# A change to a kernel

A Trainium2 kernel in raw Bass. Each change is traced through the code before it is run; then its result is given, and at the end why.

## The inputs

From the reference program:

~~~python
D_MODEL = 2048
BATCH = 1
SEQ = 256
DEPTH = 1
ATTN_WIDTH = D_MODEL // 2
ATTN_HEAD_DIM = 128
N_ATTN_HEADS = ATTN_WIDTH // ATTN_HEAD_DIM
SSM_WIDTH = D_MODEL - ATTN_WIDTH
SSM_HEAD_DIM = 64
N_SSM_HEADS = SSM_WIDTH // SSM_HEAD_DIM
N_SSM_GROUPS = 2
SSM_HEADS_PER_GROUP = N_SSM_HEADS // N_SSM_GROUPS
D_STATE = 128
SSM_CONV = 4
SSM_CHUNK = 256
SSM_CONV_CH = SSM_WIDTH + 2 * N_SSM_GROUPS * D_STATE
MOBA_BLOCK = 256
MOBA_TOPK = 3
MOBA_Q_CHUNK = 32
REL_BUCKETS = 32
REL_MAX_DIST = 128
FFN_DIM = 5632
FFN_CONV = 3
IN_COLS = 3 * ATTN_WIDTH + 2 * SSM_WIDTH + 2 * N_SSM_GROUPS * D_STATE + N_SSM_HEADS
EPS = 1e-6
GRID_W = 64
MEM_LEN = 256
NA_HEADS = 8
NA_HEAD_DIM = 128
NA_WIDTH = NA_HEADS * NA_HEAD_DIM
NA_ROWS_MAX = 8
NA_COLS = 16
MLA_HEADS = 8
MLA_Q_RANK = 512
MLA_KV_RANK = 256
MLA_NOPE_DIM = 128
MLA_ROPE_DIM = 64
MLA_V_DIM = 128
MLA_QK_DIM = MLA_NOPE_DIM + MLA_ROPE_DIM
MLA_WIDTH = MLA_HEADS * MLA_V_DIM
ROPE_THETA = 10000.0
Q_BLOCK = 128
X_HEADS = 4
def setup_inputs(seed=0):
    out = dict(first_inputs(seed))
    for name, value in second_inputs(seed + 1).items():
        if name != "x":
            out[name + "_2"] = value
    return out
def setup_inputs(seed=0):
    import zlib
    import numpy as np
    out = dict(_drawn_inputs(seed))
    spreads = {}
    factors = {'norm_mix_g': 2.761,
     'conv_ssm_b': 8.0,
     'd_skip': 4.111,
     'ssm_norm_g': 3.47,
     'norm_ffn_g': 3.278,
     'conv_ffn_b': 8.0,
     'ln_mix_2': 2.926,
     'q_norm_2': 8.0,
     'kv_norm_2': 4.916,
     'na_out_norm_2': 5.122,
     'mla_out_norm_2': 5.479,
     'ln_mem_2': 8.0,
     'mem_norm_2': 8.0,
     'ln_ffn_2': 5.037,
     'final_norm_2': 2.789}
    for name, (base, spread) in spreads.items():
        noise = np.random.default_rng([zlib.crc32(name.encode()), seed]).standard_normal(out[name].shape)
        drawn = base * np.exp(spread * noise) if base else spread * noise
        out[name] = __import__('jax').numpy.asarray(drawn.astype(out[name].dtype))
    for name, factor in factors.items():
        out[name] = (out[name] * factor).astype(out[name].dtype)
    return out
~~~

## The kernel

This version passes the check below. Parts that the changes do not touch are left out, as marked.

~~~python
from contextlib import ExitStack
import numpy as np
import concourse.bass as bass
from concourse import mybir
F32 = mybir.dt.float32
F32R = mybir.dt.float32r
I32 = mybir.dt.int32
ALU = mybir.AluOpType
ACT = mybir.ActivationFunctionType
AX_X = mybir.AxisListType.X
P = 128
D = 2048
S = 256
# ... lines 14 to 18 left out
HALF = TILE // 2
RAW = 4
SLOTS = 4
# ... lines 22 to 27 left out
STREAM = [("xk", 16), ("xv", 16), ("xs", 8), ("dt", 1), ("bz", 12), ("qkv", 24), ("wb", 8), ("wa", 8), ("up", 88), ("down", 44),
# ... lines 29 to 35 left out
H0 = {k: 2 * v for k, v in T0.items()}
GROUPS = [("msum", 1), ("xk", 4), ("xv", 4), ("xs", 2), ("dt", 1), ("bz", 3), ("qkv", 6), ("wb", 4), ("wa", 4), ("up", 22), ("down", 2),
          ("wc", 2), ("wq", 2), ("krot", 1), ("wk", 8), ("uq", 3), ("rot", 1), ("ukv", 4), ("wa2", 6),
          ("wb2", 6), ("xq", 7), ("xo", 7), ("gu", 22), ("down2", 2)]
G0, _g = {}, 0
for _name, _n in GROUPS:
    G0[_name] = _g
# ... lines 43 to 66 left out
    V0[_name] = _v
    _v += _n
NVEC = _v
CONST = [("tri", 256), ("after", 128), ("ident", 128), ("cos", 256), ("sin", 256), ("rot", 128), ("fold", 32)]
C0, _c = {}, 0
for _name, _n in CONST:
# ... lines 73 to 79 stand in the diff
    AL0[_name], TMP0[_name] = _a, _t
    _a += _n
    _t += _n * _ring
def al_before(name):
    return AL0[name]
def moba_at(u):
    return AL0["moba"] + u if u < 2 else AL0["moba2"] + u - 2
def tmp_before(name):
    return TMP0[name]
K0 = {"mem": 0, "mix": 4, "ffn": 8, "lnmix": 12, "qkv": 20, "lnmem": 22, "lnffn": 26}
NORM = {_n: _i + 1 for _i, _n in enumerate(["mem", "mix", "mixs", "moba", "ffn", "lnmix", "qkv", "na", "mla",
# ... lines 91 to 116 left out
def block_program(nc, stream, ada, xT, memT, vecs, consts, onehot, relb, rpb_dram, fin_row, out, rel_small,
                  rel_dram, k_dram, v_dram):
    ctx = ExitStack()
    with ctx:
        def sb(name, shape, dt=F32):
            return ctx.enter_context(nc.sbuf_tensor(name, shape, dt))
        def sem(name):
            return ctx.enter_context(nc.semaphore(name))
        raw = sb("raw", [P, RAW, TILE])
        w_hi = sb("w_hi", [P, SLOTS, HALF], F32R)
        w_lo = sb("w_lo", [P, SLOTS, HALF], F32R)
        res = sb("res", [P, 16, S])
        a_both = sb("a_both", [P, 16, 2, S], F32R)
        a_hi, a_lo = a_both[:, :, 0, :], a_both[:, :, 1, :]
        arena = sb("arena", [P, 15 * 1024])
        with nc.sbuf_tensor("work", [P, 4096], F32) as work, nc.sbuf_tensor("rstd", [P, 3 * S], F32) as rstd:
# ... lines 133 to 141 left out
        mod = sb("mod", [P, 6, 16])
# ... lines 143 to 162 left out
        bias = work[:, 0:1024].rearrange("p (r n) -> p r n", r=2)
# ... lines 164 to 169 left out
        ps = ctx.enter_context(nc.psum_tensor("ps", [P, 8, 512], F32))
# ... lines 171 to 176 left out
        row_a, row_b, row_c = rstd[:, 0:S], rstd[:, S:2 * S], rstd[:, 2 * S:3 * S]
# ... lines 178 to 183 left out
        def res_tok(q):
            return res[:, 4 * q:4 * q + 4, :].rearrange("p (t c) n -> p t (c n)", t=2)
# ... lines 186 to 189 left out
        def over_chunks(row, n):
            return row.unsqueeze(1).broadcast_to([P, n, S])
        def sq2(k, n=4):
            return sq[:, k % 2, 0:n * S].rearrange("p (c t) -> p c t", t=S)
        def tmp_of(k):
            return tmp[:, k % 2, :].rearrange("p (c t) -> p c t", t=S)
        def head_gain(h):
# ... lines 197 to 202 stand in the diff
            return arena[:, 10240 + k * S:10240 + (k + 1) * S]
        def ada_part(p):
            return ps[:, 4 + 2 * p:6 + 2 * p, :].rearrange("p b n -> p (b n)")
        def stage(g):
            return arena[:, g * 1024:(g + 1) * 1024]
# ... lines 208 to 213 left out
        half_used = sem("half_used")
        evac = [sem("evac0"), sem("evac1")]
# ... lines 216 to 220 left out
        tmp_ready, ah_ready, al_ready = sem("tmp_ready"), sem("ah_ready"), sem("al_ready")
# ... lines 222 to 242 left out
        s_gain, rt_ready, rt_copied = sem("s_gain"), sem("rt_ready"), sem("rt_copied")
        tok_done, last_y, fsq_ready, fin_ready = sem("tok_done"), sem("last_y"), sem("fsq_ready"), sem("fin_ready")
        sq2_ready, sq2_done = sem("sq2_ready"), sem("sq2_done")
        r_ready, r_summed, row_ready = sem("r_ready"), sem("r_summed"), sem("row_ready")
        tok_ps, tok_ready = sem("tok_ps"), sem("tok_ready")
# ... lines 248 to 254 stand in the diff
            return vec[:, V0[name] + i:V0[name] + i + n]
        def const(name, a=0, b=None):
            width = dict(CONST)[name]
            return con[:, C0[name] + a:C0[name] + (width if b is None else b)]
        def acc(G):
            return ps[:, 2 * (G % 2):2 * (G % 2) + 2, :].rearrange("p b (c t) -> p (b c) t", t=S)
# ... lines 261 to 273 left out
        def head_out(u, chunks):
            if chunks == 1:
                return ps[:, 6 + u % 2:7 + u % 2, 0:S]
            return acc(u)[:, 0:chunks, :]
        def seen(u, qt):
            return P if u < 8 and qt == 0 else S
        def keys(u, qt):
            return slice((qt + 1) * S - seen(u, qt), (qt + 1) * S)
# ... lines 282 to 287 left out
        def _(sp):
            def stream_tile(t, first=False, i=None, step=4):
                if not first:
                    sp.wait_ge(lo_ready, 2 * t - 2 * RAW + 2 if i is None else i * 2 * step + (2 * t - 2 * RAW + 2))
                sp.dma_start(raw[:, t % RAW], stream[t if i is None else i * step + t])\
                  .then_inc(raw_landed[t % RAW], 16)
            def ada_row(n):
                if ADA_LAST[n] is not None:
                    sp.wait_ge(ada_used, ADA_LAST[n] + 1)
                if n == ADA_Z:
                    sp.wait_ge(sq2_done, 4)
                if ADA_AT[n] < 2048 and n < ADA_Z + 4:
                    sp.wait_ge(spill[ADA_AT[n] // 1024], 16)
# ... lines 301 to 307 stand in the diff
            def mem_quad(q):
                sp.dma_start(region(0, 16)[:, 4 * q:4 * q + 4, :], memT[:, 4 * q:4 * q + 4, :])\
                  .then_inc(s_mem[q], 16)
            sp.dma_start(raw[:, 0, 0:HALF], stream[0][:, 0:HALF]).then_inc(first_landed, 16)
            mem_quad(0)
            sp.dma_start(raw[:, 0, HALF:TILE], stream[0][:, HALF:TILE]).then_inc(raw_landed[0], 16)
# ... lines 314 to 322 left out
            for t in range(4, T0["up"]):
                if t == T0["dt"]:
                    sp.wait_ge(lo_ready, 2 * t - 2 * RAW + 2)
                    sp.dma_start(raw[:, t % RAW, 0:2 * P], stream[t][:, 0:2 * P]).then_inc(raw_landed[t % RAW], 16)
                else:
                    stream_tile(t)
                if 14 <= t < 18:
                    q = t - 14
                    sp.dma_start(res[:, 4 * q:4 * q + 4, :], xT[:, 4 * q:4 * q + 4, :]).then_inc(s_res[q], 16)
# ... lines 332 to 340 left out
            with sp.Fori(0, 8) as g:
                for s in range(8):
                    stream_tile(101 + s, i=g, step=8)
                    if s % 2 == 0:
                        n = g * 4 + (160 + s // 2)
                        sp.wait_ge(ada_used, n - 1)
                        sp.dma_start(ada_slot(160 + s // 2 % 2), ada[n]).then_inc(ada_landed[s // 2 % 2], 16)
            def stream_tiles(a, b):
                turns = (b - a) // 4
                with sp.Fori(0, turns) as g:
# ... lines 351 to 361 left out
            sp.wait_ge(o_ready, 29)
            sp.wait_ge(ada_summed, 6)
            sp.dma_start(gain_row, fin_row.rearrange("p (q n) -> p q n", q=4)).then_inc(s_gain, 16)
            stream_tiles(T0["gu"] + 6, TILES)
            def result(q, t):
                sp.dma_start(out[t * P:(t + 1) * P, 512 * q:512 * q + 512], res_tok(q)[:, t, :]).then_inc(s_out, 16)
            for t in range(2):
                sp.wait_ge(out_scaled, t + 1)
                result(0, t)
                for q in range(2, 4):
                    sp.wait_ge(out_ready, 2 * t + q - 1)
                    result(q, t)
            sp.wait_ge(s_out, 128)
        @block.gpsimd
        def _(pool):
            pool.memset(ones[:, :], 1.0).then_inc(ones_ready, 1)
            def low_part(h, i=None):
                pool.wait_ge(hi_ready, h + 1 if i is None else i * 8 + (h + 1))
                pool.tensor_tensor(w_lo[:, h % SLOTS], raw_half(h), w_hi[:, h % SLOTS].bitcast(F32),
                                   ALU.subtract).then_inc(lo_ready, 1)
# ... lines 382 to 387 left out
        def _(act):
            def hi(h, base):
# ... lines 390 to 396 left out
                if h is not None or base >= SLOTS:
                    act.wait_ge(half_used, n - SLOTS + 1)
                act.copy(w_hi[:, base % 4],
                         raw[:, tile_slot, (base % 2) * HALF:(base % 2 + 1) * HALF]).then_inc(hi_ready, 1)
            def his(base, n, h=None):
                for i in range(n):
                    hi(h, base + i)
            def group_done(halves):
                act.wait_ge(half_used, halves)
# ... lines 406 to 413 left out
            def res_quad(q):
                return res[:, 4 * q:4 * q + 4, :]
            def operand(name, q, at, free):
                k = tmp_before(name) + q
                act.wait_ge(tmp_ready, k + 1)
                act.wait_ge(half_used, free)
                act.copy(a_hi[:, at:at + 4, :], tmp_of(k)).then_inc(ah_ready, 1)
            def load_bias(u, kind, h):
                slot = bias[:, u % 2, :]
                if kind == "moba":
# ... lines 424 to 428 left out
            def exp_head(u):
                act.wait_ge(max_ready, u + 1)
                src = logit[:, u % 2, :] if u < 16 else ps[:, 4 + u % 2, :]
                for qt in range(2):
                    ins = act.activation(prob[:, u % 2, keys(u, qt)], src[:, keys(u, qt)],
                                         ACT.Exp, bias=small[:, 4 * (u % 2) + qt:4 * (u % 2) + qt + 1],
                                         scale=1.0 if u < 16 else 192 ** -0.5,
                                         accum_out=small[:, 8 + 4 * (u % 2) + qt:9 + 4 * (u % 2) + qt])
                ins.then_inc(exp_done, 1)
                if u < 6:
                    load_bias(u + 2, "moba", u + 2)
# ... lines 440 to 445 left out
            def head_operand(u, queries, at, gain, free):
# ... lines 447 to 449 left out
                act.wait_ge(half_used, free)
                act.activation(a_hi[:, at, :], o, ACT.Copy, scale=gain).then_inc(ah_ready, 1)
# ... lines 452 to 458 left out
            for q in range(4):
                act.wait_ge(s_mem[q], 16)
                if q >= 2:
                    act.wait_ge(al_ready, q - 1)
                gained(tmp_of(q), memory[:, 4 * q:4 * q + 4, :], lambda j: col("mem_g", 4 * q + j)).then_inc(tmp_ready, 1)
                operand("mem", q, 4 * q, 0)
                his(1 + q, 1)
            square2(0, memory[:, 0:4, :])
            square2(1, memory[:, 4:8, :])
            act.dma_start(con[:, :], consts).then_inc(s_const, 16)
            def spill_out(g):
# ... lines 470 to 485 stand in the diff
                    square2(2, memory[:, 8:12, :])
                if h == 4:
                    square2(3, memory[:, 12:16, :])
                if h == 6:
                    act.wait_ge(rel_row, 1)
                    act.dma_start(rel_small, tab_row).then_inc(scr_stored, 16)
                if h in (29, 31, 33, 35):
                    q = (29, 31, 33, 35).index(h)
                    act.wait_ge(s_res[q], 16)
                    square2(K0["mix"] + q, res_quad(q))
                if h in (44, 50, 57):
                    g = (44, 50, 57).index(h)
# ... lines 498 to 502 left out
                    for t in range(2):
                        ins = act.activation(st[:, t, :], acc_tok(G)[:, t, :], ACT.Copy, scale=tok(0, t))
                    ins.then_inc(evac[G % 2], 1)
                    if g == 2:
                        spill_out(6)
# ... lines 508 to 525 stand in the diff
            hx, hb, hq = H0["xs"], H0["bz"], H0["qkv"]
            def rel_rows(j):
                dst = bass.AP(rel_dram.tensor, 2 * j * P * REL, [[REL, P], [P * REL, 2], [1, REL]])
                src = bass.AP(rel_small.tensor, 2 * j * REL, [[0, P], [REL, 2], [1, REL]])
                act.dma_start(dst, src).then_inc(scr_stored, 16)
            his(hx + 4, 8)
# ... lines 532 to 537 left out
            conv_silu(G0["xs"], xs_r[:, 0:4, :], 0)
            his(hx + 13, 8)
            conv_silu(G0["xs"] + 1, xs_r[:, 4:8, :], 1)
# ... lines 541 to 548 left out
            for j in range(2):
# ... lines 550 to 553 left out
                act.activation(z_r[:, 4 * j:4 * j + 4, :], acc(G), ACT.Silu).then_inc(evac[G % 2], 1)
# ... lines 555 to 558 left out
            def qkv_out(g):
# ... lines 560 to 566 left out
                if g < 4:
                    act.copy(region(0, 16)[:, 4 * g:4 * g + 4, :], acc(G)).then_inc(evac[G % 2], 1)
# ... lines 569 to 571 left out
            def mixs_high(q):
                act.wait_ge(y_scaled, q + 1)
                act.wait_ge(half_used, hq + 46 + 2 * q)
                act.copy(a_hi[:, 8 + 4 * q:12 + 4 * q, :], z_r[:, 4 * q:4 * q + 4, :]).then_inc(ah_ready, 1)
# ... lines 576 to 662 left out
            act.activation(row_b, ps[:, 4, 0:S], ACT.Ln, scale=1.0 / D, bias=small[:, 36:37]).then_inc(log_ready, 1)
            act.wait_ge(log_ready, 1)
            act.activation(row_a, row_b, ACT.Exp, scale=-0.5).then_inc(root_ready, 1)
            for c in range(16):
                act.wait_ge(fs_ready, c + 1)
                if c == 0:
                    act.wait_ge(half_used, hu)
# ... lines 670 to 675 left out
            def hidden_high(name, n):
# ... lines 677 to 682 left out
                act.wait_ge(half_used, H0[name] + (2 * n - 6 if n < 2 else 4 * (n - 1) + late))
                quad, a = n % 11, (n % 2) * 4
                act.copy(a_hi[:, a:a + 4, :], hidden[:, 4 * quad:4 * quad + 4, :]).then_inc(hs_ready, 1)
# ... lines 686 to 698 left out
            def second_sums(name, g, i=None):
                halves = H0[name] + 8 * g + 8
                act.wait_ge(half_used, halves if i is None else i * 16 + halves)
# ... lines 702 to 720 left out
            def with_gain(name, q, gain):
                if q >= 2:
                    act.wait_ge(al_ready, al_before(name) + q - 1)
                k = tmp_before(name) + q
                gained(tmp_of(k), res[:, 4 * q:4 * q + 4, :], gain).then_inc(tmp_ready, 1)
# ... lines 726 to 729 left out
            def fin_squares(q):
                square2(K0["lnmix"] + 2 * q, res_quad(q))
                act.wait_ge(sq2_ready, K0["lnmix"] + 2 * q + 1)
                gained(res_quad(q), res_quad(q), lambda j: col("fin_g", 4 * q + j)).then_inc(fg_ready, 1)
# ... lines 734 to 757 left out
            gained(ckv_r[:, 0:4, :], ckv_r[:, 0:4, :], lambda j: col("q_g", j)).then_inc(tmp_ready, 1)
# ... lines 759 to 762 left out
            gained(ckv_r[:, 4:6, :], ckv_r[:, 4:6, :], lambda j: col("kv_g", j), 2).then_inc(tmp_ready, 1)
# ... lines 764 to 772 left out
            def side(i):
                if i == 2:
                    act.wait_ge(tmp_ready, t_qkv + 1)
                    act.wait_ge(half_used, hw2 + 58)
                    act.copy(a_hi[:, 8:12, :], ckv_r[:, 0:4, :]).then_inc(ah_ready, 1)
                if i == 3:
                    act.wait_ge(tmp_ready, t_qkv + 2)
                    act.wait_ge(half_used, hw2 + 59)
                    act.copy(a_hi[:, 12:14, :], ckv_r[:, 4:6, :]).then_inc(ah_ready, 1)
                if i in (14, 15):
# ... lines 783 to 787 left out
                    for t in range(2):
                        ins = act.activation(v2_r[:, t, 512 * j:512 * j + 512], acc_tok(G)[:, t, :], ACT.Copy,
                                             scale=tok(1, t))
# ... lines 791 to 810 left out
            act.wait_ge(al_ready, al_before("mla") + 8)
# ... lines 812 to 834 left out
            def exp_x(u):
                act.wait_ge(max_ready, u + 1)
                for qt in range(2):
                    ins = act.activation(prob[:, u % 2, qt * S:(qt + 1) * S], ps[:, 4, qt * S:(qt + 1) * S],
                                         ACT.Exp, bias=small[:, 4 * (u % 2) + qt:4 * (u % 2) + qt + 1],
                                         scale=512 ** -0.5,
# ... lines 841 to 845 left out
            def xo_high(q, src):
                act.wait_ge(half_used, hx + 29 + q)
                act.copy(a_hi[:, 4 * q:4 * q + 4, :], src).then_inc(ah_ready, 1)
            for x in range(4):
# ... lines 850 to 867 left out
                else:
                    act.wait_ge(half_used, hx + 32)
                    act.copy(a_hi[:, 12:14, :], x_out()[:, 0:2, :]).then_inc(ah_ready, 1)
                    act.wait_ge(o_ready, u + 2)
                    act.copy(a_hi[:, 14:16, :], x_out()[:, 2:4, :]).then_inc(ah_ready, 1)
# ... lines 873 to 941 left out
            def fin2_scaled(t):
                act.wait_ge(fin_ready, t + 1)
                for q in range(2):
                    y = res_tok(q)[:, t, :]
                    act.activation(y, y, ACT.Copy, scale=fin_y[:, t:t + 1]).then_inc(out_scaled if q == 0 else out_own, 1)
# ... lines 947 to 959 left out
        def _(pe):
            def wait_half(h, i=None, step=0):
                pe.wait_ge(lo_ready, h + 1 if i is None else i * step + (h + 1))
            def wait_high(h, i=None, step=0):
                pe.wait_ge(hi_ready, h + 1 if i is None else i * step + (h + 1))
            def half_T(h, out4, c0, first, last, chunks=4, i=None, step=0):
                def cols(k, f):
                    return slice(k * 512 + f * P, k * 512 + (f + 1) * P)
                wait_high(h, i, step)
                for k in range(2):
                    for f in range(chunks):
                        o, w = out4[:, f, :], cols(k, f)
                        pe.matmul(o, w_hi[:, h % SLOTS, w], a_hi[:, c0 + k, :], start=first and k == 0 and f % 2 == 0,
                                  stop=False, skip_group_check=True)
                        pe.matmul(o, w_hi[:, h % SLOTS, w], a_lo[:, c0 + k, :], start=False, stop=False,
                                  skip_group_check=True)
                wait_half(h, i, step)
                for k in range(2):
                    for f in range(chunks):
# ... lines 979 to 984 stand in the diff
                wait_high(h)
                for k in range(2):
                    pe.wait_ge(fh_ready, chunks_ready + k)
                    for f in range(4):
                        pe.matmul(acc_two(g)[:, f, 0, :], w_hi[:, h % SLOTS, cols(k, f)], a_hi[:, c0 + k, :],
                                  start=first and k == 0, stop=False, skip_group_check=True)
                    pe.wait_ge(fl_ready, chunks_ready + k)
                    for f in range(4):
                        pe.matmul(acc_two(g)[:, f, 1, :], w_hi[:, h % SLOTS, cols(k, f)], a_lo[:, c0 + k, :],
                                  start=False, stop=last and k == 1, skip_group_check=True)
                wait_half(h)
                for k in range(2):
                    for f in range(4):
                        mm = pe.matmul(acc_two(g)[:, f, 0, :], w_lo[:, h % SLOTS, cols(k, f)], a_hi[:, c0 + k, :],
                                       start=False, stop=last and k == 1, skip_group_check=True)
                mm.then_inc(half_used, 1)
            def half_two(h, g, c0, first, last, i=None, step=0, turned=0):
                def cols(k, f):
                    return slice(k * 512 + f * P, k * 512 + (f + 1) * P)
                wait_high(h, i, step)
                for k in range(2):
                    for f in range(4):
                        pe.matmul(acc_two(g + turned)[:, f], w_hi[:, h % SLOTS, cols(k, f)], a_both[:, c0 + k],
                                  start=first and k == 0, stop=False, skip_group_check=True)
                wait_half(h, i, step)
                for k in range(2):
                    for f in range(4):
                        mm = pe.matmul(acc_two(g + turned)[:, f, 0, :], w_lo[:, h % SLOTS, cols(k, f)],
                                       a_hi[:, c0 + k, :], start=False, stop=last and k == 1, skip_group_check=True)
                mm.then_inc(half_used, 1)
            def half_pair(h, G, c0, first, last):
                def cols(k, f):
                    return slice(k * 256 + f * P, k * 256 + (f + 1) * P)
                wait_high(h)
                for k in range(4):
                    for f in range(2):
                        pe.matmul(acc_pair(G)[:, f], w_hi[:, h % SLOTS, cols(k, f)], a_both[:, c0 + k],
                                  start=first and k == 0, stop=False, skip_group_check=True)
                wait_half(h)
                for k in range(4):
                    for f in range(2):
                        mm = pe.matmul(acc_pair(G)[:, f, 0, :], w_lo[:, h % SLOTS, cols(k, f)], a_hi[:, c0 + k, :],
                                       start=False, stop=last and k == 3, skip_group_check=True)
                mm.then_inc(half_used, 1)
# ... lines 1029 to 1040 left out
            def half_N(h, out2, c0, first, last, i=None, step=0):
# ... lines 1042 to 1055 left out
                mm.then_inc(half_used, 1)
            def al_quad(k):
                pe.wait_ge(al_ready, k)
# ... lines 1059 to 1068 left out
            def groups(kind, name, a, b, al=None):
                G, h = G0[name], H0[name]
                if al is not None:
                    group(kind, G + a, h + 8 * a, al)
                    a += 1
                if (b - a) // 2 >= 2:
                    n = (b - a) // 2
                    with pe.Fori(0, n) as i:
                        group(kind, G + a, h + 8 * a, i=i)
                        group(kind, G + a + 1, h + 8 * a + 8, i=i)
                    a += 2 * n
                for g in range(a, b):
                    group(kind, G + g, h + 8 * g)
            def half_of(kind, name, n, per=8, c0=0, al=None):
# ... lines 1083 to 1086 left out
                if al is not None and s % 2 == 0:
                    al_quad(al + s // 2 + 1)
                if kind == "T":
                    half_T(h, acc(G), c0 + 2 * s, s == 0, s == per - 1)
                else:
                    half_N(h, acc_tok(G), c0 + 2 * s, s == 0, s == per - 1)
            def ada_sum(s, bank=7, at=0):
# ... lines 1094 to 1097 left out
                for r in range(4):
                    mm = pe.matmul(ps[32 * r:32 * r + 32, bank, at:at + 16], const("fold"), blocks[:, r, :],
                                   start=True, stop=True, skip_group_check=True)
                mm.then_inc(ada_summed, 1)
            def row_sums(name, *sums_):
                pe.wait_ge(r_ready, NORM[name])
                for o, parts in sums_:
                    for k, r in enumerate(parts):
                        mm = pe.matmul(o, ones[:, :], r, start=k == 0, stop=k == len(parts) - 1,
                                       skip_group_check=True)
# ... lines 1108 to 1118 left out
            for n in range(64):
                if n == 7:
                    row_sums("mem", (ps[:, 7, 0:S], early4))
# ... lines 1122 to 1129 left out
                if n == 43:
                    row_sums("mix", (ps[:, 6, 0:S], early4))
                if n == 62:
                    ada_sum(1)
                if n < 32:
# ... lines 1135 to 1141 stand in the diff
            wait_half(h + 1)
            o = acc_tok(G)[0:16, 0, 0:S]
            for k in range(16):
                w = slice(k * 16, (k + 1) * 16)
                pe.matmul(o, w_hi[:, h % 4, w], a_hi[:, k, :], start=k == 0, stop=False, skip_group_check=True)
                pe.matmul(o, w_hi[:, h % 4, w], a_lo[:, k, :], start=False, stop=False, skip_group_check=True)
                mm = pe.matmul(o, w_lo[:, h % SLOTS, w], a_hi[:, k, :], start=False, stop=k == 15,
                               skip_group_check=True)
            mm.then_inc(half_used, 2)
# ... lines 1151 to 1156 left out
            for n in range(24):
# ... lines 1158 to 1161 left out
                half_of("T", "bz", n)
            def beside(a, b):
                for h in range(a, b):
                    n = h - H0["qkv"]
                    if n < 48:
                        half_of("T" if n < 32 else "N", "qkv", n)
                    else:
                        half_of("T", "wb", n - 48, 4, 8, al_before("mixs") if n < 52 else None)
# ... lines 1170 to 1183 left out
            for g in range(2):
                pe.matmul(ps[:, 4 + g, 0:S], bc_r[:, g, 0:P], bc_r[:, 2 + g, :], start=True, stop=True,
                          skip_group_check=True)
                pe.matmul(ps[:, 4 + g, S:S + P], bc_r[:, g, P:S], bc_r[:, 2 + g, P:S], start=True,
                          stop=True, skip_group_check=True).then_inc(gram_ready, 1)
            def segment(h):
# ... lines 1190 to 1195 left out
                for k, r in enumerate((seg_hi, seg_lo)):
                    pe.matmul(o[:, 0:S + P], after_r[:, :], r[:, h % 2, :], start=k == 0, stop=False, skip_group_check=True)
                for k, r in enumerate((seg_hi, seg_lo)):
                    mm = pe.matmul(o[:, P:S], ones_r[:, :], r[:, h % 2, S:S + P], start=False, stop=k == 1,
                                   skip_group_check=True)
# ... lines 1201 to 1227 left out
            def scores(u):
# ... lines 1229 to 1237 left out
                for qt in range(2):
                    o = ps[:, 4 + u % 2, keys(u, qt)]
                    a = slice(qt * P, (qt + 1) * P)
                    if u < 16:
                        mm = pe.matmul(o, q_r[:, h, a], k_r[:, h, 0:seen(u, qt)], start=True, stop=True,
                                       skip_group_check=True)
                    else:
                        pe.matmul(o, qn_r[:, h, a], kn_r[:, h, :], start=True, stop=False, skip_group_check=True)
                        mm = pe.matmul(o, ckv_r[:, h // 2, a], ckv_r[:, 6 + h % 2, :], start=False, stop=True,
                                       skip_group_check=True)
                mm.then_inc(s_ready, 1)
            def bank_free(u):
                if u >= 2:
                    pe.wait_ge(al_ready, moba_at(u - 2) + 1 if u < 10 else al_before("na") + u - 9)
# ... lines 1252 to 1306 left out
            for p in range(2):
                for s in range(4):
# ... lines 1309 to 1311 left out
                    for k in range(2):
                        for f in range(2 * p, 2 * p + 2):
                            w = slice(k * 512 + f * P, k * 512 + (f + 1) * P)
                            o, c = acc(G)[:, f, :], 2 * s + k
                            pe.matmul(o, w_hi[:, h % SLOTS, w], a_hi[:, c, :], start=c == 0 and f % 2 == 0, stop=False,
                                      skip_group_check=True)
                            pe.matmul(o, w_hi[:, h % SLOTS, w], a_lo[:, c, :], start=False, stop=False,
                                      skip_group_check=True)
                            mm = pe.matmul(o, w_lo[:, h % SLOTS, w], a_hi[:, c, :], start=False, stop=c == 7,
                                           skip_group_check=True)
                    if p == 1:
                        mm.then_inc(half_used, 1)
# ... lines 1324 to 1330 left out
            for p in range(2):
# ... lines 1332 to 1335 left out
                for j in range(2 * p, 2 * p + 2):
                    mm = pe.matmul(ps[:, 4, 0:S], ones[:, :], sq2(K0["ffn"] + 3)[:, j, :], start=False, stop=j == 3,
                                   skip_group_check=True)
# ... lines 1339 to 1355 left out
            def down(name, hs0):
# ... lines 1357 to 1379 left out
                def last_step(n):
                    pe.wait_ge(hl_ready, hs0 + n + 1)
                    for t in range(2):
                        a = slice(t * P, (t + 1) * P)
                        for s in range(4):
                            h, c0 = base + 4 * n + s, n % 2 * 4 + 2 * (s % 2)
# ... lines 1386 to 1388 left out
                            for k in range(2):
                                w = slice(k * 512, k * 512 + 512)
                                pe.matmul(o, a_hi[:, c0 + k, a], w_hi[:, h % SLOTS, w], start=False, stop=False,
                                          skip_group_check=True)
                                pe.matmul(o, a_lo[:, c0 + k, a], w_hi[:, h % SLOTS, w], start=False, stop=False,
                                          skip_group_check=True)
# ... lines 1395 to 1427 left out
            def win2_half(n):
# ... lines 1429 to 1441 left out
                c0 = (2 * s + 8) % 16
# ... lines 1443 to 1446 left out
            def rotate(name, G, chunks):
                pe.wait_ge(evac[G % 2], G // 2)
                for j, c in enumerate(chunks):
                    mm = pe.matmul(acc(G)[:, j, :], const("rot"), ckv_r[:, c, :], start=True, stop=True,
                                   skip_group_check=True)
# ... lines 1452 to 1569 left out
            def values_x(u):
# ... lines 1571 to 1574 left out
                if x == 3:
                    pe.wait_ge(al_ready, al_before("xo") + 3)
# ... lines 1577 to 1588 left out
            for x in range(4):
# ... lines 1590 to 1600 left out
                for n in range(7 if x < 3 else 6, 8):
                    if x == 3 and n == 7:
                        al_quad(al_before("xo") + 5)
# ... lines 1604 to 1607 left out
            for n in range(7):
                half_of("T", "gu", n, al=al_before("lnffn"))
            row_sums("lnffn", (ps[:, 4, 0:S], four))
            half_of("T", "gu", 7)
            def turn_residual(q):
                if q >= 2:
                    pe.wait_ge(rt_copied, q - 1)
                for t in range(2):
                    for j in range(4):
                        mm = pe.transpose(turned_quad(q)[:, t, j * P:(j + 1) * P],
                                          res[:, 4 * q + j, t * P:(t + 1) * P], ident)
                mm.then_inc(rt_ready, 1)
            for n in range(8, 16):
                if n == 10:
                    pe.wait_ge(row_ready, 6)
                    transposed(row_a, ps[:, 7, 0:S])
                if n == 12:
                    pe.wait_ge(tok_ready, 4)
                if n in (11, 12, 14, 15):
                    turn_residual((11, 12, 14, 15).index(n))
                half_of("T", "gu", n)
# ... lines 1629 to 1635 left out
        @block.vector
        def _(dve):
            linked = [0]
            def link(ins):
                linked[0] += 1
# ... lines 1641 to 1646 stand in the diff
                hs, u, r = n // 16, n % 16 // 8, n % 8
                a = ps[:, 5, :]
                dve.wait_ge(ada_landed[ADA_SEM[n]], 16 * ADA_TURN[n])
                for j in range(2):
                    ck, x = small[:, 16 + 2 * r + j:17 + 2 * r + j], ada_slot(n)[:, 512 * j:512 * j + 512]
# ... lines 1652 to 1716 left out
            def ada_mod(s, bank=7, at=0):
                dve.wait_ge(ada_summed, s + 1)
                sl = ADA_ORDER[s]
                dve.tensor_tensor(mod[:, s, :], ps[:, bank, at:at + 16], col("b_ada", 16 * sl, 16), ALU.add)\
                   .then_inc(mod_ready, 1)
                dve.wait_ge(mod_ready, s + 1)
                if sl in (1, 4):
                    g = col("mix_g" if sl == 1 else "ffn_g", 0, 16)
                    dve.scalar_tensor_tensor(out=mod[:, s, :], in0=mod[:, s, :], scalar=1.0, in1=g,
                                             op0=ALU.add, op1=ALU.mult).then_inc(mod_scaled, 1)
                    dve.wait_ge(mod_scaled, 1 if sl == 1 else 2)
# ... lines 1728 to 1753 left out
            def low(name, q, at, src):
                dve.wait_ge(ah_ready, al_before(name) + q + 1)
                dve.tensor_tensor(a_lo[:, at:at + 4, :], src, a_hi[:, at:at + 4, :].bitcast(F32),
                                  ALU.subtract).then_inc(al_ready, 1)
            def low_of_ring(name, q, at):
# ... lines 1759 to 1769 stand in the diff
            def pair_rows(dst, G, row, halves):
                dve.wait_ge(half_used, halves)
                hi, lo = acc_pair(G)[:, :, 0, :], acc_pair(G)[:, :, 1, :]
                link(dve.tensor_tensor(dst, hi, over_chunks(row, 2), ALU.mult))
                link(dve.tensor_tensor(lo, lo, over_chunks(row, 2), ALU.mult))
                settle()
                dve.tensor_tensor(dst, lo, dst, ALU.add).then_inc(evac[G % 2], 1)
            def pair_residual(q, s, G, halves, row=None):
                dve.wait_ge(half_used, halves)
                hi, lo = acc_pair(G)[:, :, 0, :], acc_pair(G)[:, :, 1, :]
                r = res[:, 4 * q + 2 * s:4 * q + 2 * s + 2, :]
                if row is not None:
                    link(dve.tensor_tensor(hi, hi, over_chunks(row, 2), ALU.mult))
                    link(dve.tensor_tensor(lo, lo, over_chunks(row, 2), ALU.mult))
# ... lines 1784 to 1794 left out
            def front(u):
# ... lines 1796 to 1799 left out
                if u < 16:
                    b = bias[:, u % 2, :]
# ... lines 1802 to 1828 left out
            def head_low(u, at, gain, n):
                dve.wait_ge(ah_ready, n)
                dve.scalar_tensor_tensor(out=a_lo[:, at, :], in0=ps[:, 6 + u % 2, 0:S], scalar=gain,
                                         in1=a_hi[:, at, :].bitcast(F32), op0=ALU.mult, op1=ALU.subtract)\
                   .then_inc(al_ready, 1)
# ... lines 1834 to 1836 left out
            def residual(q, src, halves, signal, gate=None):
                dve.wait_ge(half_used, halves)
# ... lines 1839 to 1847 left out
            def hidden_low(hs0, n):
                dve.wait_ge(hs_ready, hs0 + n + 1)
                quad, a = n % 11, (n % 2) * 4
                dve.tensor_tensor(a_lo[:, a:a + 4, :], hidden[:, 4 * quad:4 * quad + 4, :],
                                  a_hi[:, a:a + 4, :].bitcast(F32), ALU.subtract).then_inc(hl_ready, 1)
# ... lines 1853 to 1876 left out
            def conv_ssm(name, g, j, par):
                G = G0[name] + g
                dve.wait_ge(half_used, H0[name] + 8 * g + 8)
                if j == 2:
                    dve.wait_ge(silu_ready, 1)
                convolve(conv[:, par], acc(G), lambda c, t: col("cs_w", 4 * (4 * j + c) + t),
# ... lines 1883 to 1890 left out
            for q in range(4):
                low_of_ring("mem", q, 4 * q)
# ... lines 1893 to 1903 left out
            means("mem", (v, D))
# ... lines 1905 to 1910 left out
            for h in range(7, 64):
# ... lines 1912 to 1916 left out
                if h in (30, 32, 34, 36):
                    q = (h - 30) // 2
                    add_up(K0["mix"] + q, early(q))
                    if q == 3:
                        parts_ready(7)
                if h == 40:
                    boundary(0)
                if h == 43:
                    means("mix", (ps[:, 6, 0:S], D))
                    root(ps[:, 6, 0:S], ps[:, 6, S:2 * S], row_a)
# ... lines 1927 to 1942 stand in the diff
            dve.wait_ge(s_const, 16)
            rows_to(hx + 5)
            conv_ssm("xs", 0, 0, 0)
            rows_to(hx + 11)
            conv_ssm("xs", 1, 1, 1)
            G = G0["dt"]
            dve.wait_ge(half_used, H0["dt"] + 2)
# ... lines 1950 to 1997 left out
            dve.tensor_tensor(dts[:, 5, :], dts[:, 11, :], dts[:, 4, :], ALU.subtract).then_inc(dts_ready, 1)
# ... lines 1999 to 2071 left out
            dve.wait_ge(al_ready, moba_at(7) + 1)
# ... lines 2073 to 2078 left out
            means("moba", (v, 1024))
# ... lines 2080 to 2083 left out
            def wa_out(q, a, b):
# ... lines 2085 to 2087 left out
                else:
                    dve.wait_ge(half_used, ha + 4 * q + 4)
                for j in range(a, b):
                    o = acc(G)[:, j, :]
                    ins = dve.scalar_tensor_tensor(out=o, in0=o, scalar=mod[:, 2, 4 * q + j:4 * q + j + 1],
# ... lines 2093 to 2095 left out
                return dve.tensor_tensor(res_quad(q)[:, a:b, :], acc(G)[:, a:b, :], res_quad(q)[:, a:b, :], ALU.add)
# ... lines 2097 to 2113 left out
            u = ps[:, 4, S:2 * S]
            dve.wait_ge(log_ready, 1)
            link(dve.tensor_scalar(u, ps[:, 4, 0:S], 1.0 / D, EPS, ALU.mult, ALU.add))
            settle()
            dve.wait_ge(root_ready, 1)
            link(dve.scalar_tensor_tensor(out=u, in0=u, scalar=-0.5, in1=row_a, op0=ALU.mult, op1=ALU.mult))
# ... lines 2120 to 2126 stand in the diff
                if c >= 8:
                    dve.wait_ge(fl_ready, c - 7)
                dve.scalar_tensor_tensor(out=ffn_pair(c // 2)[:, c % 2, :], in0=res[:, c, :], scalar=mod[:, 3, c:c + 1],
                                         in1=row_p, op0=ALU.mult, op1=ALU.mult).then_inc(fs_ready, 1)
            def ffn_low(c):
                dve.wait_ge(fh_ready, c + 1)
                dve.scalar_tensor_tensor(out=a_lo[:, c, :], in0=ffn_pair(c // 2)[:, c % 2, :], scalar=mod[:, 4, c:c + 1],
                                         in1=a_hi[:, c, :].bitcast(F32), op0=ALU.add, op1=ALU.subtract)\
# ... lines 2135 to 2201 left out
            def residual_row(q, src, halves, signal, count, row):
                dve.wait_ge(half_used, halves)
# ... lines 2204 to 2206 left out
                dve.tensor_tensor(res_quad(q), res_quad(q), t, ALU.add).then_inc(signal, 1)
# ... lines 2208 to 2217 left out
            def gated_out(q, halves, signal):
                dve.wait_ge(half_used, halves)
# ... lines 2220 to 2246 left out
            dve.tensor_tensor(row_a, row_b, row_c, ALU.mult).then_inc(row_ready, 1)
# ... lines 2248 to 2299 left out
            def out_tok(dst, G, i, halves):
                dve.wait_ge(half_used, halves)
# ... lines 2302 to 2311 left out
            def side(i):
                if i == 2:
                    low("qkv", 0, 8, ckv_r[:, 0:4, :])
                if i == 3:
                    dve.wait_ge(ah_ready, al_before("qkv") + 2)
                    dve.tensor_tensor(a_lo[:, 12:14, :], ckv_r[:, 4:6, :], a_hi[:, 12:14, :].bitcast(F32),
                                      ALU.subtract).then_inc(al_ready, 1)
# ... lines 2319 to 2338 left out
            for u in range(8, 24):
# ... lines 2340 to 2354 left out
                if u == 17:
                    v = ps[:, 6, S:2 * S]
                    dve.wait_ge(al_ready, al_before("na") + 9)
# ... lines 2358 to 2408 left out
            for p in range(2):
                dve.wait_ge(ah_ready, al_before("xo") + 4 + p)
                dve.tensor_tensor(a_lo[:, 12 + 2 * p:14 + 2 * p, :], x_out()[:, 2 * p:2 * p + 2, :],
                                  a_hi[:, 12 + 2 * p:14 + 2 * p, :].bitcast(F32), ALU.subtract).then_inc(al_ready, 1)
# ... lines 2413 to 2436 left out
            def gate_rows(g, i=None):
                if g < 2:
                    dve.wait_ge(half_used, hg + 8 * g + 8)
# ... lines 2440 to 2463 left out
            def token_out(q, halves, signal):
                dve.wait_ge(half_used, halves)
# ... lines 2466 to 2495 left out
            def token_scaled(q, t):
                y = res_tok(q)[:, t, :]
                dve.scalar_tensor_tensor(out=y, in0=y, scalar=fin_y[:, t:t + 1], in1=gain_row[:, q, :],
                                         op0=ALU.mult, op1=ALU.mult).then_inc(out_ready, 1)
# ... lines 2500 to 2520 left out
def _tiles(w, cols=512, chunks=4):
# ... lines 2522 to 2525 left out
def _in_pairs(w, first=0, last=None):
    w = [w[:, 512 * g:512 * g + 512] for g in range(w.shape[1] // 512)]
    last = len(w) if last is None else last
# ... lines 2529 to 2541 left out
    after = (p[:, None] > p[None, :]).astype(np.float32)
# ... lines 2543 to 2630 left out
~~~

## The check

Each version is built for the chip and then run in the instruction-level simulator with its race detector on. The run must end, and the outputs must be finite and agree with the reference within bounds. A version can fail by a data race, a semaphore race, a deadlock, NaN or inf, wrong values, a read of memory that it has not written, or a refusal by the build. The simulator fills memory that was never written with NaN and refuses most reads of bytes that still belong to an earlier tile. The race detector takes semaphore waits and drains, with what follows from them, as order. Queue order serves between TensorE's matmuls and transposes, except in the row-tile case below; on another engine it does not order a compute instruction's write after an earlier compute instruction's read, whatever the distance. It also counts as data races, when nothing orders them, two engines on one PSUM bank and 32-partition quadrant, reads included; two matmuls from different row tiles of one tiling mode into one bank and quadrant; and two Pool instructions in which different Q7 cores both read or both write the same 16 partitions, the cores being counted from each operand's start partition. A wait on an engine's compute instruction covers its earlier compute instructions. Most reads of SBUF or PSUM bytes last written under another tensor's name are refused, padding included.

## Change 1, to the kernel above

~~~diff
--- before.py
+++ after.py
@@ -73,7 +73,7 @@
     C0[_name] = _c
     _c += _n
 NCONST = _c
-SPLITS = [("mem", 4, 1), ("mix", 4, 1), ("moba", 2, 0), ("mixs", 2, 0), ("moba2", 6, 0), ("lnmix", 4, 1),
+SPLITS = [("mem", 4, 1), ("mix", 0, 0), ("moba", 2, 0), ("mixs", 2, 0), ("moba2", 6, 0), ("lnmix", 4, 1),
           ("qkv", 2, 1), ("na", 8, 0), ("mla", 8, 0), ("lnmem", 4, 1), ("xo", 5, 0), ("lnffn", 4, 1)]
 AL0, TMP0, _a, _t = {}, {}, 0, 0
 for _name, _n, _ring in SPLITS:
@@ -197,6 +197,8 @@
             return col("na_g", h) if h < 8 else col("mla_g", h - 8)
         def x_out():
             return ps[:, 6:8, :].rearrange("p b (c t) -> p (b c) t", t=S)
+        def mix_part(c):
+            return ps[:, 5 + c % 3, 0:S]
         def ffn_pair(p):
             return work[:, 2048 + p % 4 * 512:2560 + p % 4 * 512].rearrange("p (c t) -> p c t", t=S)
         def early(k):
@@ -248,7 +250,8 @@
         last_res, last_sq = sem("last_res"), sem("last_sq")
         wa_pair, log_ready, root_ready = sem("wa_pair"), sem("log_ready"), sem("root_ready")
         fs_ready, fh_ready, fl_ready = sem("fs_ready"), sem("fh_ready"), sem("fl_ready")
-        xr_ready, mod_scaled = sem("xr_ready"), sem("mod_scaled")
+        mod_scaled = sem("mod_scaled")
+        ms_ready, mh_ready, ml_ready = sem("ms_ready"), sem("mh_ready"), sem("ml_ready")
         lc_ready, two_added = sem("lc_ready"), sem("two_added")
         fg_ready, hsq_ready, gs_ready = sem("fg_ready"), sem("hsq_ready"), sem("gs_ready")
         def col(name, i=0, n=1):
@@ -301,7 +304,7 @@
                 if ADA_AT[n] == 10240 and n < ADA_Q + 4:
                     sp.wait_ge(gram_ready, 2)
                 if ADA_AT[n] == 15360 and n < ADA_Q + 4:
-                    sp.wait_ge(al_ready, al_before("mix") + 4)
+                    sp.wait_ge(al_ready, al_before("mix"))
                 if n == ADA_X:
                     sp.wait_ge(r_ready, NORM["mixs"])
                 sp.dma_start(ada_slot(n), ada[n]).then_inc(ada_landed[ADA_SEM[n]], 16)
@@ -470,16 +473,11 @@
                 G = G0["xk"] + g
                 act.wait_ge(evac[G % 2], G // 2 + 1)
                 act.dma_start(k_dram[g] if g < 4 else v_dram[g - 4], stage(g)).then_inc(spill[g], 16)
-            def mix_operand(q):
-                k = tmp_before("mix") + q
-                act.wait_ge(xr_ready, q + 1)
-                t = tmp_of(k)
-                for j in range(4):
-                    c = 4 * q + j
-                    ins = act.activation(t[:, j, :], t[:, j, :], ACT.Identity, bias=mod[:, 1, c:c + 1],
-                                         scale=mod[:, 0, c:c + 1])
-                ins.then_inc(tmp_ready, 1)
-                operand("mix", q, 4 * q, 58 + 2 * q)
+            def mix_high(q):
+                act.wait_ge(half_used, 58 + 2 * q)
+                for c in range(4 * q, 4 * q + 4):
+                    act.wait_ge(ms_ready, c + 1)
+                    act.activation(a_hi[:, c, :], mix_part(c), ACT.Identity, bias=mod[:, 1, c:c + 1]).then_inc(mh_ready, 1)
             for h in range(2, 64):
                 hi(None, h + 3)
                 if h == 3:
@@ -508,18 +506,18 @@
                 if h == 61:
                     act.wait_ge(mod_ready, 2)
                     act.wait_ge(mod_scaled, 1)
-                    mix_operand(0)
+                    mix_high(0)
                 if h == 62:
-                    mix_operand(1)
+                    mix_high(1)
+            his(67, 1)
+            mix_high(2)
+            mix_high(3)
             group_done(64)
             G = G0["xv"] + 3
             st = stage(7).rearrange("p (t n) -> p t n", t=2)
             for t in range(2):
                 ins = act.activation(st[:, t, :], acc_tok(G)[:, t, :], ACT.Copy, scale=tok(0, t))
             ins.then_inc(evac[G % 2], 1)
-            mix_operand(2)
-            his(67, 1)
-            mix_operand(3)
             spill_out(7)
             for g in range(2):
                 spill_out(g)
@@ -979,6 +977,25 @@
                         mm = pe.matmul(out4[:, f, :], w_lo[:, h % SLOTS, cols(k, f)], a_hi[:, c0 + k, :], start=False,
                                        stop=last and k == 1, skip_group_check=True)
                 mm.then_inc(half_used, 1)
+            def half_T_chunks(h, out4, c0, first, last):
+                def cols(k, f):
+                    return slice(k * 512 + f * P, k * 512 + (f + 1) * P)
+                wait_high(h)
+                for k in range(2):
+                    pe.wait_ge(mh_ready, c0 + k + 1)
+                    for f in range(4):
+                        pe.matmul(out4[:, f, :], w_hi[:, h % SLOTS, cols(k, f)], a_hi[:, c0 + k, :],
+                                  start=first and k == 0 and f % 2 == 0, stop=False, skip_group_check=True)
+                    pe.wait_ge(ml_ready, c0 + k + 1)
+                    for f in range(4):
+                        pe.matmul(out4[:, f, :], w_hi[:, h % SLOTS, cols(k, f)], a_lo[:, c0 + k, :],
+                                  start=False, stop=False, skip_group_check=True)
+                wait_half(h)
+                for k in range(2):
+                    for f in range(4):
+                        mm = pe.matmul(out4[:, f, :], w_lo[:, h % SLOTS, cols(k, f)], a_hi[:, c0 + k, :], start=False,
+                                       stop=last and k == 1, skip_group_check=True)
+                mm.then_inc(half_used, 1)
             def half_chunks(h, g, c0, first, last, chunks_ready):
                 def cols(k, f):
                     return slice(k * 512 + f * P, k * 512 + (f + 1) * P)
@@ -1135,7 +1152,11 @@
                     half_of("T", "xk", n, al=al_before("mem") if n < 8 else None)
                 else:
                     half_of("N", "xv", n - 32)
-            groups("T", "xs", 0, 2, al=al_before("mix"))
+            G = G0["xs"]
+            pe.wait_ge(evac[G % 2], G // 2)
+            for n in range(8):
+                half_T_chunks(H0["xs"] + n, acc(G), 2 * n, n == 0, n == 7)
+            groups("T", "xs", 1, 2)
             G, h = G0["dt"], H0["dt"]
             pe.wait_ge(evac[G % 2], G // 2)
             wait_half(h)
@@ -1641,6 +1662,7 @@
                 ins.then_inc(dve_step, 1)
             def settle(extra=None):
                 dve.wait_ge(dve_step, linked[0] if extra is None else extra + linked[0])
+            row_p = ps[:, 4, 0:S]
             def chunked(ap):
                 return ap.rearrange("p (c t) -> p c t", t=S)
             def ada_narrow(n):
@@ -1759,11 +1781,6 @@
                 low(name, q, at, tmp_of(tmp_before(name) + q))
             def res_quad(q):
                 return res[:, 4 * q:4 * q + 4, :]
-            def token_scaled(name, q, n):
-                if q >= 2:
-                    dve.wait_ge(al_ready, al_before(name) + q - 1)
-                dve.tensor_tensor(tmp_of(tmp_before(name) + q), res_quad(q), over_chunks(row_a, 4), ALU.mult)\
-                   .then_inc(xr_ready, 1)
             def out_rows(dst, G, row, halves, n=4):
                 dve.wait_ge(half_used, halves)
                 dve.tensor_tensor(dst, acc(G)[:, 0:n, :], over_chunks(row, n), ALU.mult).then_inc(evac[G % 2], 1)
@@ -1927,16 +1944,26 @@
                 if h == 62:
                     boundary(1)
                 ada_rows(rows_by(h))
-                if h in (45, 48):
-                    q = (45, 48).index(h)
-                    token_scaled("mix", q, q + 1)
-                if h == 62:
-                    low_of_ring("mix", 0, 0)
-                    token_scaled("mix", 2, 3)
-            low_of_ring("mix", 1, 4)
-            token_scaled("mix", 3, 4)
-            low_of_ring("mix", 2, 8)
-            low_of_ring("mix", 3, 12)
+                if h == 52:
+                    link(dve.tensor_copy(row_p, row_a))
+                    settle()
+            def mix_scaled(c):
+                if c >= 3:
+                    dve.wait_ge(ml_ready, c - 2)
+                dve.scalar_tensor_tensor(out=mix_part(c), in0=res[:, c, :], scalar=mod[:, 0, c:c + 1], in1=row_p,
+                                         op0=ALU.mult, op1=ALU.mult).then_inc(ms_ready, 1)
+            def mix_low(c):
+                dve.wait_ge(mh_ready, c + 1)
+                dve.scalar_tensor_tensor(out=a_lo[:, c, :], in0=mix_part(c), scalar=mod[:, 1, c:c + 1],
+                                         in1=a_hi[:, c, :].bitcast(F32), op0=ALU.add, op1=ALU.subtract)\
+                   .then_inc(ml_ready, 1)
+            mix_scaled(0)
+            mix_scaled(1)
+            for c in range(16):
+                mix_low(c)
+                if c < 14:
+                    mix_scaled(c + 2)
+            dve.wait_ge(ml_ready, 16)
             hx, hb, hq, hw, ha = H0["xs"], H0["bz"], H0["qkv"], H0["wb"], H0["wa"]
             def rows_to(h):
                 ada_rows(rows_by(h))
@@ -2120,7 +2147,6 @@
             settle()
             link(dve.tensor_tensor(u, u, row_a, ALU.mult))
             settle()
-            row_p = ps[:, 4, 0:S]
             link(dve.scalar_tensor_tensor(out=row_p, in0=u, scalar=1.5, in1=row_a, op0=ALU.add, op1=ALU.mult))
             settle()
             def ffn_scaled(c):
~~~

### Trace

1. Hunks in order.
 - `SPLITS`: `("mix", 0, 0)` moves every later `al_before` and `tmp_before` down by 4.
 - `mix_part(c)`: `ps[:, 5 + c % 3, 0:S]`, banks 5, 6, 7.
 - Semaphores: `xr_ready` goes; `ms_ready, mh_ready, ml_ready` arrive.
 - SP: the 15360 slot waits `al_before("mix")`, without `+ 4`.
 - ACT: `mix_high(q)` replaces `mix_operand(q)`; quads 2 and 3 move ahead of `group_done(64)`.
 - PE: `half_T_chunks` for the first `xs` group; `groups("T", "xs", 1, 2)` for the second.
 - DVE: `row_p` in bank 4, copied at h == 52; `token_scaled(name, ...)` and `low_of_ring("mix", ...)` go; `mix_scaled`, `mix_low` and a final wait arrive.

2. Counts. mem gives `al_ready` 1..4, so `al_before("mix")` is 4 and "moba" also starts at 4. No mix instruction now increments `ah_ready`, `al_ready` or `tmp_ready`: `mix_high` increments `mh_ready`, `mix_low` increments `ml_ready`. `low` waits `al_before(name) + q + 1` on `ah_ready`, which loses the same four. `tmp_of` uses `k % 2`, and a shift of 4 keeps the parity. Every later printed al, ah or tmp threshold is formed from these tables; the count is consistent.

3. Does the DVE/ACT ring collide in a PSUM bank?
 - First trips: `mix_scaled(0)` writes bank 5, `mix_scaled(1)` bank 6. ACT c=0 waits `ms_ready` 1 and reads bank 5 while DVE may write bank 6. `mix_low(0)` waits `mh_ready` 1 and reads bank 5; ACT may be in bank 6. `mix_scaled(2)` writes bank 7. `mix_low(1)` reads bank 6; then `mix_scaled(3)` waits `ml_ready` 1 and rewrites bank 5, whose ACT read ended before `mh_ready` 1.
 - Middle, c=7: `mix_low(7)` in bank 6, ACT at most in c=8, bank 7; `mix_scaled(9)` waits `ml_ready` 7 and writes bank 5, last read by `mix_low(6)`. ACT cannot enter c=9 before `ms_ready` 10.
 - Last: `mix_scaled(15)` (bank 5) waits `ml_ready` 13; `mix_low(14)` and `mix_low(15)` finish.
 The engines never share a bank; the own-queue write after read has the explicit `c - 2` wait.

4. Are the operands legal? `mix_scaled` has `res` in SBUF and `row_p` in PSUM, one PSUM tensor. `mix_low` has `mix_part` in PSUM and `a_hi` in SBUF. The Trainium skill's PSUM page allows VectorE one PSUM tensor input and 4-byte writes; all are fp32 or F32R. The pointer scalar `mod` does not count.

5. Arithmetic. Old: `Identity(res*row_a, scale=mod 0, bias=mod 1)`, split high and low. New: `(res*mod0)*row_p`, ACT adds mod 1 into `a_hi`, DVE forms `(part + mod1) - a_hi`. Same value to rounding. ACT waits `mod_ready` 2 and `mod_scaled` 1 at h == 61; DVE's `ada_mod` waits its own increments.

6. Is `a_hi` free? Halves 56..63 read chunks 2s and 2s+1. Quad 0 waits `half_used` 58 (chunks 0..3 read by halves 56, 57); quad 3 waits 64. `a_lo` chunk c is written after `mh_ready` c+1, which follows that wait.

7. PE. `xs` is G = 9, waiting `evac[1]` >= 4: groups 1, 3, 5, 7, the last evacuated at h == 57. Half 64 waits `mh_ready` 1, starts f=0 (clears the first bank's bits), f=1 overwrites on clear bits, f=2 starts the second bank; `a_lo` products add after `ml_ready` 1. For k=1 the waits are 2. Half 71 waits 16. The low-weight matmuls reuse `a_hi` already awaited. Group 10 and `dt` follow the 16 waits in PE order.

8. Can ACT's block at h == 61 close a cycle? By then it has issued `hi(64)`. `mix_high(0)` needs `ms_ready` 1, which comes only after DVE leaves `range(7, 64)`. DVE at h == 62 needs `ada_summed` 2, issued by PE at n == 62, whose earlier halves have their high parts. Halves 62 and 63 do too. Pool can reach `lo_ready` 65, letting SP issue tile 35 (2*35 - 6 = 64). Rows taken by `rows_by(62)` and `rows_by(63)` must be loaded by then; that schedule is left out. Tile 35 belongs to half 70, well ahead of row 63's place, so no cycle is visible.
 Then ACT h == 62 does `hi(65)` (`half_used` 62) and quad 1; h == 63 does `hi(66)`; `his(67, 1)` needs 64. PE halves 64..67 have weights, and half 68 gets its own from `his(hx + 4, 8)`, after the spills. `hi(68)` needs `half_used` 65, which half 64 gives with no later ACT work. G = 8's evacuation, now after the mix, is first needed on PE by group 10.

9. Who else touches banks 4..7 from h == 52 on? PE: `row_sums("mix")` in bank 6 at n == 43, read by `means` at h == 43; `ada_sum(1)` in bank 7 at n == 62, read by `ada_mod` under `mod_ready`, awaited before DVE writes bank 7. The `xv` and `xs` accumulators lie in banks 0..3. ACT's evacuations too.

10. Does ada scratch destroy `row_p` or get destroyed? `ada_part(0)` covers banks 4 and 5, `ada_part(1)` 6 and 7, `ada_narrow` bank 5. Rows 32..63 belong to the sum at 62. If parts alternate by 16 rows and rows 32..47 end before h == 52, rows 48..63 sit in banks 6 and 7, which would leave bank 4 intact. The choosing lines and `rows_by` are left out, so this stays open. The second risk is a sum begun after row 63 and still live in bank 5 when `mix_scaled(0)` writes it. The Z slots wait for `spill[0]` and `spill[1]`, issued by ACT only after the mix, which hints that no later sum is under way; it does not prove it.

11. Does the weaker SP wait expose anything? If the 15360 slot is the tmp ring, mix no longer uses it, and `al_ready` 4 covers mem's reads. The placement is left out; the stream's `lo_ready` waits at that point also trail the `xs` halves, hence `ml_ready` 16.

12. `row_p` is written under `link` and `settle()` before any reader. Later PE writes to bank 4, such as the gram, follow half 71 in PE order, hence `ml_ready` 16, which covers the last `mix_scaled`. The removed `token_scaled(name, ...)` has no printed caller left; the later `token_scaled(q, t)` is its own definition. The `ffn_scaled` closure still finds `row_p`.

13. Weighing: printed semaphores, banks and counts all agree. The riskiest new access is `row_p` and `mix_part` beside the ada partial sums, unseen in part; ring reuse is closed by `dve.wait_ge(ml_ready, c - 2)`. The forecast is a pass, with wrong values from an overwritten partial sum or row the main alternative, then a same-queue race on ada scratch.

Verdict before the run: it passes the check (chance of passing: 74 in 100).

### Result

The version passed the check. It also gave the right result on a Trainium2 chip.

## Why change 1 passed

A near version failed with a data race:

~~~text
RaceCondition: Single-core race (core 0)
WRITE(ps) without proper synchronization with prior op READ(ps) which is DVE instruction #128, but this WRITE is only synchronized with DVE instructions through #127.
[cut]
~~~

From that version to this one:

~~~diff
--- before.py
+++ after.py
@@ -1949,4 +1949,6 @@
                     settle()
             def mix_scaled(c):
+                if c >= 3:
+                    dve.wait_ge(ml_ready, c - 2)
                 dve.scalar_tensor_tensor(out=mix_part(c), in0=res[:, c, :], scalar=mod[:, 0, c:c + 1], in1=row_p,
                                          op0=ALU.mult, op1=ALU.mult).then_inc(ms_ready, 1)
@@ -1962,4 +1964,5 @@
                 if c < 14:
                     mix_scaled(c + 2)
+            dve.wait_ge(ml_ready, 16)
             hx, hb, hq, hw, ha = H0["xs"], H0["bz"], H0["qkv"], H0["wb"], H0["wa"]
             def rows_to(h):
~~~

The place most easily broken is the reuse of `mix_part(c)`, `ps[:, 5 + c % 3, 0:S]`. `mix_scaled(3)` overwrites bank 5, which ACT and then `mix_low(0)` read. ACT's read is ordered by `mh_ready`. DVE's own read is not ordered by its queue: the check states that, off TensorE, queue order does not order a write after an earlier read. `dve.wait_ge(ml_ready, c - 2)` supplies that order, at c=3 for `mix_low(0)` and at c=15 for `mix_low(12)`.

The near version lacks this wait. Its DVE order is s0, s1, low0, s2, low1, s3. Before s3 the latest wait is `mh_ready` 2, whose ACT instruction waited for `ms_ready` 2, given by s1. Order therefore reaches s1 and stops just before low0. The message has this shape: READ(ps) #128, order only through #127. The likely pair is `mix_low(0)` and `mix_scaled(3)`; the message names neither.

The added `dve.wait_ge(ml_ready, 16)` does the same at the end. `mh_ready` 16 covers only `mix_scaled(15)`, leaving the reads of `mix_low(14)` and `mix_low(15)` unordered with DVE writes to those banks that come before a wait such as `half_used` 72, which half 71 gives after PE's own wait for `ml_ready` 16. A version with only one of the two waits was not run. The deciding rule comes from the check, and the message agrees.

The trace in hindsight. Step 3 decided it: it runs the three-bank ring at c=3, 9 and 15 and closes each rewrite with `ml_ready` 1, 7 and 13, which recount correctly. The `ml_ready` 16 of steps 11 and 12 is PE's wait in half 71; DVE's closing wait appears only in step 1 as "a final wait", and the trace never says that it orders the last `mix_low` reads before later DVE writes. Steps 8, 10 and 11 rested on left-out lines: `rows_by`, the ada bank choice and slot placement. Step 11's claim that the stream waits "also trail the `xs` halves" is a guess. The pass settles steps 8 and 10 for this version: no deadlock, and no ada sum damages `row_p` or the ring. It also shows that the weaker SP wait races with nothing, without showing why.

To carry over. When a DVE/ACT ping-pong through a small ring of PSUM banks replaces a buffered hand-off, check that a wait or an explicit drain orders each DVE rewrite after DVE's own last read of that bank, and the last reads before later writes there; of DVE's reads, the other engine's semaphore covers only those that engine had waited for.
